# Filler matmuls on the tensor engine after each layer norm's mean-square reduction

A Trainium2 kernel in raw Bass, reviewed for correctness before it was run.

## The reference

~~~python
import jax, jax.numpy as jnp
from jax import lax
import numpy as np
D_MODEL = 1024
BATCH = 1
SEQ = 512
DEPTH = 2
D_MIX = D_MODEL
RET_HEADS = 4
RET_DK = D_MIX // 16
RET_DV = D_MIX // 16
HG_HEADS = 4
HG_DK = D_MIX // 16
HG_DV = D_MIX // 16
GDN_HEADS = 4
GDN_DK = D_MIX // 8
GDN_DV = D_MIX // 8
GDN_CONV = 4
FFN_CONV = 3
D_FF = ((8 * D_MODEL // 3 + 127) // 128) * 128
RET_CHUNK = 64
HG_CHUNK = 16
GDN_CHUNK = 64
ROPE_BASE = 10000.0
NORM_EPS = 1e-6
EXP_CLIP = 80.0
PROJ_SPLITS = (
    RET_HEADS * RET_DK, RET_HEADS * RET_DK, RET_HEADS * RET_DV, RET_HEADS * RET_DV,
    HG_HEADS * HG_DK, HG_HEADS * HG_DK, HG_HEADS * HG_DV, HG_HEADS * HG_DV,
    GDN_HEADS * GDN_DK, GDN_HEADS * GDN_DK, GDN_HEADS * GDN_DV, GDN_HEADS, GDN_HEADS, GDN_HEADS * GDN_DV,
)
D_PROJ = sum(PROJ_SPLITS)
kernel_name = 'hybrid_retention_hgrn2_gdn_convffn'
def rmsnorm(x, w=None):
    xf = x.astype(jnp.float32)
    y = xf * lax.rsqrt(jnp.mean(xf * xf, axis=-1, keepdims=True) + NORM_EPS)
    if w is not None:
        y = y * w.astype(jnp.float32)
    return y.astype(x.dtype)
def l2norm(x):
    return x * lax.rsqrt(jnp.sum(x * x, axis=-1, keepdims=True) + NORM_EPS)
def causal_dwconv(x, w):
    K, C = w.shape
    return lax.conv_general_dilated(
        x, w[:, None, :].astype(x.dtype), window_strides=(1,), padding=[(K - 1, 0)],
        dimension_numbers=('NWC', 'WIO', 'NWC'), feature_group_count=C)
def rotary(x, positions):
    half = x.shape[-1] // 2
    inv_freq = ROPE_BASE ** (-jnp.arange(half, dtype=jnp.float32) / half)
    ang = positions.astype(jnp.float32)[..., None] * inv_freq
    cos, sin = jnp.cos(ang)[:, :, None, :], jnp.sin(ang)[:, :, None, :]
    x1, x2 = x[..., :half], x[..., half:]
    return jnp.concatenate([x1 * cos - x2 * sin, x1 * sin + x2 * cos], axis=-1)
def _chunks(x, C):
    B, H, T = x.shape[:3]
    return x.reshape((B, H, T // C, C) + x.shape[3:])
def masked_exp(diff, mask):
    return jnp.where(mask, jnp.exp(jnp.where(mask, diff, 0.0)), 0.0)
def diag_state_scan(U, w):
    def step(S, inp):
        U_n, w_n = inp
        return w_n * S + U_n, S
    S0 = jnp.zeros(U.shape[:2] + U.shape[3:], jnp.float32)
    _, S_prev = lax.scan(step, S0, (jnp.moveaxis(U, 2, 0), jnp.moveaxis(w, 2, 0)))
    return jnp.moveaxis(S_prev, 0, 2)
def retention_chunk(q, k, v, log_gamma):
    C = RET_CHUNK
    B, H, T, _ = q.shape
    qc, kc, vc = _chunks(q, C), _chunks(k, C), _chunks(v, C)
    idx = jnp.arange(C, dtype=jnp.float32)
    rel = idx[:, None] - idx[None, :]
    causal = rel >= 0
    lg = log_gamma[:, None, None]
    D = masked_exp(rel[None] * lg, causal[None])
    scores = jnp.einsum('bhnid,bhnjd->bhnij', qc, kc) * D[None, :, None]
    intra = jnp.einsum('bhnij,bhnje->bhnie', scores, vc)
    lg1 = log_gamma[:, None]
    q_in = qc * jnp.exp((idx + 1.0)[None] * lg1)[None, :, None, :, None]
    k_out = kc * jnp.exp((C - 1.0 - idx)[None] * lg1)[None, :, None, :, None]
    U = jnp.einsum('bhnjd,bhnje->bhnde', k_out, vc)
    N = qc.shape[2]
    w = jnp.broadcast_to(jnp.exp(C * log_gamma)[None, :, None, None, None], (1, H, N, 1, 1))
    S_prev = diag_state_scan(U, w)
    inter = jnp.einsum('bhnid,bhnde->bhnie', q_in, S_prev)
    return (intra + inter).reshape(B, H, T, -1)
def gla_chunk(q, k, v, g):
    C = HG_CHUNK
    B, H, T, _ = q.shape
    qc, kc, vc = _chunks(q, C), _chunks(k, C), _chunks(v, C)
    b = jnp.cumsum(_chunks(g, C), axis=3)
    idx = jnp.arange(C)
    causal = (idx[:, None] >= idx[None, :])[:, :, None]
    decay = masked_exp(b[:, :, :, :, None, :] - b[:, :, :, None, :, :], causal)
    scores = jnp.einsum('bhnid,bhnjd,bhnijd->bhnij', qc, kc, decay)
    intra = jnp.einsum('bhnij,bhnje->bhnie', scores, vc)
    b_last = b[:, :, :, -1:, :]
    q_in = qc * jnp.exp(b)
    k_out = kc * jnp.exp(b_last - b)
    U = jnp.einsum('bhnjd,bhnje->bhnde', k_out, vc)
    w = jnp.exp(b_last[:, :, :, 0, :])[..., None]
    S_prev = diag_state_scan(U, w)
    inter = jnp.einsum('bhnid,bhnde->bhnie', q_in, S_prev)
    return (intra + inter).reshape(B, H, T, -1)
def gated_delta_chunk(q, k, v, g, beta):
    C = GDN_CHUNK
    B, H, T, dk = q.shape
    dv = v.shape[-1]
    qc, kc, vc = _chunks(q, C), _chunks(k, C), _chunks(v, C)
    b = jnp.cumsum(_chunks(g, C), axis=-1)
    bc = _chunks(beta, C)[..., None]
    idx = jnp.arange(C)
    causal = idx[:, None] >= idx[None, :]
    strict = idx[:, None] > idx[None, :]
    decay = masked_exp(b[..., :, None] - b[..., None, :], causal)
    kb = kc * bc
    L = jnp.where(strict, jnp.einsum('bhnid,bhnjd->bhnij', kb, kc) * decay, 0.0)
    rhs = jnp.concatenate([vc * bc, kb * jnp.exp(b)[..., None]], axis=-1)
    sol = lax.linalg.triangular_solve(L, rhs, left_side=True, lower=True, unit_diagonal=True)
    u, kcd = sol[..., :dv], sol[..., dv:]
    attn = jnp.einsum('bhnid,bhnjd->bhnij', qc, kc) * decay
    q_in = qc * jnp.exp(b)[..., None]
    k_out = kc * jnp.exp(b[..., -1:] - b)[..., None]
    w = jnp.exp(b[..., -1])
    def step(S, inp):
        u_n, kcd_n, q_n, k_n, a_n, w_n = inp
        v_new = u_n - jnp.einsum('bhcd,bhde->bhce', kcd_n, S)
        o_n = jnp.einsum('bhcd,bhde->bhce', q_n, S) + jnp.einsum('bhij,bhje->bhie', a_n, v_new)
        S = S * w_n[..., None, None] + jnp.einsum('bhcd,bhce->bhde', k_n, v_new)
        return S, o_n
    xs = tuple(jnp.moveaxis(t, 2, 0) for t in (u, kcd, q_in, k_out, attn, w))
    S0 = jnp.zeros((B, H, dk, dv), jnp.float32)
    _, o = lax.scan(step, S0, xs)
    return jnp.moveaxis(o, 0, 2).reshape(B, H, T, dv)
def hybrid_mixer(h, positions, w_in, lb, conv_w, A_log, dt_bias, hg_norm_w, gdn_norm_w, w_out):
    B, T, _ = h.shape
    f32 = jnp.float32
    proj = h @ w_in
    split_at = np.cumsum(PROJ_SPLITS)[:-1].tolist()
    (rq, rk, rv, rg, hq, hf, hi, hg, gq, gk, gv, ga, gb, gg) = jnp.split(proj, split_at, axis=-1)
    def heads(t, H):
        return t.astype(f32).reshape(B, T, H, -1)
    def bhtd(t):
        return jnp.transpose(t, (0, 2, 1, 3))
    rq_h = rotary(heads(rq, RET_HEADS), positions)
    rk_h = rotary(heads(rk, RET_HEADS), positions) * RET_DK ** -0.5
    log_gamma = jnp.log1p(-jnp.exp2(-5.0 - jnp.arange(RET_HEADS, dtype=f32)))
    o = retention_chunk(bhtd(rq_h), bhtd(rk_h), bhtd(heads(rv, RET_HEADS)), log_gamma)
    o_ret = (rmsnorm(bhtd(o)) * jax.nn.silu(heads(rg, RET_HEADS))).reshape(B, T, -1)
    z = heads(hf, HG_HEADS)
    lb_h = lb.astype(f32).reshape(HG_HEADS, HG_DK)
    log_f = jax.nn.log_sigmoid(z) + jnp.log1p(lb_h * jnp.exp(jnp.minimum(-z, EXP_CLIP)))
    k_in = (1.0 - lb_h) * jax.nn.sigmoid(-z)
    o = gla_chunk(bhtd(jax.nn.silu(heads(hq, HG_HEADS))), bhtd(k_in), bhtd(heads(hi, HG_HEADS)), bhtd(log_f))
    o_hg = (rmsnorm(bhtd(o), hg_norm_w) * jax.nn.silu(heads(hg, HG_HEADS))).reshape(B, T, -1)
    qkv = jax.nn.silu(causal_dwconv(jnp.concatenate([gq, gk, gv], axis=-1), conv_w).astype(f32))
    cq, ck, cv = jnp.split(qkv, [GDN_HEADS * GDN_DK, 2 * GDN_HEADS * GDN_DK], axis=-1)
    q = l2norm(cq.reshape(B, T, GDN_HEADS, GDN_DK)) * GDN_DK ** -0.5
    k = l2norm(ck.reshape(B, T, GDN_HEADS, GDN_DK))
    v = cv.reshape(B, T, GDN_HEADS, GDN_DV)
    g = -jnp.exp(A_log.astype(f32)) * jax.nn.softplus(ga.astype(f32) + dt_bias.astype(f32))
    beta = jax.nn.sigmoid(gb.astype(f32))
    o = gated_delta_chunk(bhtd(q), bhtd(k), bhtd(v), jnp.transpose(g, (0, 2, 1)), jnp.transpose(beta, (0, 2, 1)))
    o_gdn = (rmsnorm(bhtd(o), gdn_norm_w) * jax.nn.silu(heads(gg, GDN_HEADS))).reshape(B, T, -1)
    mixed = jnp.concatenate([o_ret, o_hg, o_gdn], axis=-1).astype(h.dtype)
    return mixed @ w_out
def conv_ffn(h, w_up, conv_w, conv_b, w_down):
    u = causal_dwconv(h @ w_up, conv_w) + conv_b
    gate, val = jnp.split(u, 2, axis=-1)
    return (jax.nn.silu(gate) * val) @ w_down
def setup_inputs(seed: int = 0) -> dict:
    key = jax.random.key(seed)
    ks = jax.random.split(key, 18)
    f32 = jnp.float32
    nrm = lambda k, s: jax.random.normal(k, s, f32)
    dt = jnp.exp(jax.random.uniform(ks[6], (DEPTH, GDN_HEADS), f32, np.log(1e-3), np.log(1e-1)))
    return {
        'x': nrm(ks[0], (BATCH, SEQ, D_MODEL)),
        'positions': jnp.broadcast_to(jnp.arange(SEQ, dtype=jnp.int32), (BATCH, SEQ)),
        'norm1_w': 1.0 + 0.02 * nrm(ks[1], (DEPTH, D_MODEL)),
        'w_in': nrm(ks[2], (DEPTH, D_MODEL, D_PROJ)) * D_MODEL ** -0.5,
        'hg_lb_logits': 0.5 * nrm(ks[3], (DEPTH, HG_HEADS * HG_DK)),
        'gdn_conv_w': nrm(ks[4], (DEPTH, GDN_CONV, GDN_HEADS * (2 * GDN_DK + GDN_DV))) * GDN_CONV ** -0.5,
        'gdn_A_log': jnp.log(jax.random.uniform(ks[5], (DEPTH, GDN_HEADS), f32, 1.0, 16.0)),
        'gdn_dt_bias': dt + jnp.log(-jnp.expm1(-dt)),
        'hg_norm_w': 1.0 + 0.02 * nrm(ks[7], (DEPTH, HG_DV)),
        'gdn_norm_w': 1.0 + 0.02 * nrm(ks[8], (DEPTH, GDN_DV)),
        'w_out': nrm(ks[9], (DEPTH, D_MIX, D_MODEL)) * D_MIX ** -0.5,
        'norm2_w': 1.0 + 0.02 * nrm(ks[10], (DEPTH, D_MODEL)),
        'w_up': nrm(ks[11], (DEPTH, D_MODEL, 2 * D_FF)) * D_MODEL ** -0.5,
        'ffn_conv_w': nrm(ks[12], (DEPTH, FFN_CONV, 2 * D_FF)) * FFN_CONV ** -0.5,
        'ffn_conv_b': 0.01 * nrm(ks[13], (DEPTH, 2 * D_FF)),
        'w_down': nrm(ks[14], (DEPTH, D_FF, D_MODEL)) * D_FF ** -0.5,
        'final_norm_w': 1.0 + 0.02 * nrm(ks[15], (D_MODEL,)),
    }
def reference(x, positions, norm1_w, w_in, hg_lb_logits, gdn_conv_w, gdn_A_log, gdn_dt_bias,
              hg_norm_w, gdn_norm_w, w_out, norm2_w, w_up, ffn_conv_w, ffn_conv_b, w_down,
              final_norm_w):
    p = jax.nn.softmax(hg_lb_logits.astype(jnp.float32), axis=0)
    lower_bounds = jnp.maximum(jnp.cumsum(p, axis=0) - p[0:1], 0.0)
    for layer in range(DEPTH):
        h = rmsnorm(x, norm1_w[layer])
        x = x + hybrid_mixer(h, positions, w_in[layer], lower_bounds[layer], gdn_conv_w[layer],
                             gdn_A_log[layer], gdn_dt_bias[layer], hg_norm_w[layer],
                             gdn_norm_w[layer], w_out[layer])
        h = rmsnorm(x, norm2_w[layer])
        x = x + conv_ffn(h, w_up[layer], ffn_conv_w[layer], ffn_conv_b[layer], w_down[layer])
    return rmsnorm(x, final_norm_w)
_drawn_inputs = setup_inputs
def setup_inputs(seed=0):
    import zlib
    import numpy as np
    out = dict(_drawn_inputs(seed))
    spreads = {}
    factors = {'hg_lb_logits': 3.114,
     'hg_norm_w': 6.26,
     'gdn_norm_w': 5.162,
     'norm2_w': 2.802,
     'ffn_conv_b': 5.584,
     'final_norm_w': 2.861}
    for name, (base, spread) in spreads.items():
        noise = np.random.default_rng([zlib.crc32(name.encode()), seed]).standard_normal(out[name].shape)
        drawn = base * np.exp(spread * noise) if base else spread * noise
        out[name] = __import__('jax').numpy.asarray(drawn.astype(out[name].dtype))
    for name, factor in factors.items():
        out[name] = (out[name] * factor).astype(out[name].dtype)
    return out
~~~

## The kernel before

This version passed the check below.

Parts that the change does not touch are left out, as marked.

~~~python
from contextlib import ExitStack
import numpy as np
import concourse.bass as bass
from concourse import mybir
F32 = mybir.dt.float32
F32R = mybir.dt.float32r
I32 = mybir.dt.int32
ACT = mybir.ActivationFunctionType
ALU = mybir.AluOpType
P = 128
D_MODEL = 1024
SEQ = 512
DEPTH = 2
C = 128
NC = SEQ // C
KT = D_MODEL // P
HEADS = 4
D_FF = 2816
FT = D_FF // P
EPS = 1e-6
COPY_UNITS, CONV_UNITS, GATE_UNITS = 10, 12, 10
IN_UNITS = COPY_UNITS + CONV_UNITS + GATE_UNITS
OUT_UNITS = KT
UP_UNITS = 2 * FT
DOWN_UNITS = FT
UNITS = IN_UNITS + OUT_UNITS + UP_UNITS + DOWN_UNITS
CONV0, GATE0 = COPY_UNITS, COPY_UNITS + CONV_UNITS
OUT0, UP0, DOWN0 = IN_UNITS, IN_UNITS + OUT_UNITS, IN_UNITS + OUT_UNITS + UP_UNITS
LEVELS = [1, 2, 4, 8, 16, 32, 64]
JOINS = 4 * (len(LEVELS) - 1)
STEPS = JOINS + 2
GROUPS = HEADS * (len(LEVELS) + 1)
RING = 4
# ... lines 34 to 36 left out
FIRST_STEP = [k for n in range(len(LEVELS)) for k in range(STEPS) if HEADS * n in groups_of(k)]
LEVEL_AFTER = {FIRST_STEP[n - RING + 1]: n for n in range(RING, len(LEVELS))}
CONSTS = {}
# ... lines 40 to 45 left out
N_CONST = _at
PARAMS = {}
# ... lines 48 to 52 left out
N_PARAM = _at
PER_LAYER = dict(
# ... lines 55 to 67 left out
def build(nc, x_in, pos_in, const_in, par_in, lb_in, fin_in, w_in, out):
    ctx = ExitStack()
    with ctx:
        def sb(name, shape, dt=F32, where=ctx):
            return where.enter_context(nc.sbuf_tensor(name, shape, dt))
        s = {name: ctx.enter_context(nc.semaphore(name)) for name in PER_LAYER}
        per = PER_LAYER
        setup_loaded = ctx.enter_context(nc.semaphore("setup_loaded"))
        x_loaded = ctx.enter_context(nc.semaphore("x_loaded"))
        loaded = ctx.enter_context(nc.semaphore("loaded"))
        raw_loaded = [ctx.enter_context(nc.semaphore(f"raw_loaded{i}")) for i in range(2)]
        setup_dve = ctx.enter_context(nc.semaphore("setup_dve"))
        SETUP_ANGLES, SETUP_LB = 16, 18
        setup_act = ctx.enter_context(nc.semaphore("setup_act"))
        stored = ctx.enter_context(nc.semaphore("stored"))
        carrier = ctx.enter_context(nc.semaphore("carrier"))
# ... lines 84 to 106 left out
        bank = [ctx.enter_context(nc.psum_tensor(f"bank{i}", [P, 512], F32)) for i in range(8)]
# ... lines 108 to 113 left out
        with ExitStack() as ffn_mem:
# ... lines 115 to 118 left out
            gt = sb("gt", [P, SEQ], F32, ffn_mem)
        def const(name, i=0, n=None):
            a, _n = CONSTS[name]
            n = _n if n is None else n
# ... lines 123 to 142 left out
        G = k_out
# ... lines 144 to 151 left out
        PT = area_a[:, 0:4, :]
        k_tok, v_tok = area_a[:, 4:6, :], area_b[:, 6:8, :]
        SU = area_b[:, 8:10, :]
# ... lines 155 to 170 left out
        def _(sp_):
# ... lines 172 to 185 left out
            for k in range(KT):
                sp_.wait_ge(s["x_normed"], DEPTH * 16 + k + 1)
                sp_.dma_start(out[:, k, :], gqkv[:, k, :]).then_inc(stored, 16)
            sp_.wait_ge(stored, 16 * KT)
        @block.gpsimd
        def _(pool):
            tt = nc.gpsimd.tensor_tensor
            def pair_squares(L, which):
                for k in range(0, KT, 2):
                    pool.wait_ge(s["x_squared"], L * per["x_squared"] + 8 * which + k + 2)
                    tt(gqkv[:, k, :], gqkv[:, k, :], gqkv[:, k + 1, :], ALU.add).then_inc(s["squares_paired"], 1)
            def norm_lo(L, which):
                for k in range(1, KT, 2):
                    pool.wait_ge(s["h_hi_ready"], L * per["h_hi_ready"] + 8 * which + k + 1)
                    tt(h_lo[:, k, :], gqkv[:, k, :], h_hi[:, k, :].bitcast(F32),
                       ALU.subtract).then_inc(s["h_lo_odd_ready"], 1)
            with pool.Fori(0, DEPTH) as L:
# ... lines 203 to 208 left out
                def level_diff(n):
                    half = LEVELS[n]
                    X = X_ring[n % RING].rearrange("p (g s) -> p g s", s=2 * half)
# ... lines 212 to 222 left out
                for h in range(HEADS):
                    pool.wait_ge(s["kk_qk_products"], L * per["kk_qk_products"] + h + 1)
                    pool.wait_ge(s["exp_b_ready"], L * per["exp_b_ready"] + h + 1)
                    tt(gqkv[:, h, :], gqkv[:, h, :], e_b[:, h, :], ALU.mult).then_inc(s["q_in_ready"], 1)
                    R3, G3 = chunks(R[:, h, :]), chunks(G[:, h, :])
                    one, smallest = per_chunk(ident), per_chunk(const("lvl", 0, C))
# ... lines 229 to 261 left out
        def _(act):
            A = nc.scalar.activation
            def split_hi(q, u):
                act.wait_ge(raw_loaded[u], 16 * q + 16)
                A(w_hi[:, u, :], raw[:, u, :], ACT.Copy).then_inc(s["hi_ready"], 1)
            def norm(L, which, meanwhile=None):
                nc.scalar.preload_act_table_set("natural_log_exp_and_others")
                for k in range(KT):
                    if which == 0:
                        act.wait_ge(s["x_after_ffn"], L * per["x_after_ffn"] + k + 1)
                    else:
                        act.wait_ge(s["x_after_mixer"], L * per["x_after_mixer"] + k + 1)
                    A(gqkv[:, k, :], x[:, k, :], ACT.Square).then_inc(s["x_squared"], 1)
                if meanwhile:
                    meanwhile()
                act.wait_ge(s["x_mean_square"], L * per["x_mean_square"] + which + 1)
                A(rstd[:, :], bank[2][:, :], ACT.Ln, bias=EPS).then_inc(s["rstd_log"], 1)
                act.wait_ge(s["rstd_log"], L * per["rstd_log"] + which + 1)
                A(rstd[:, :], rstd[:, :], ACT.Exp, scale=-0.5).then_inc(s["rstd_ready"], 1)
            def norm_hi(L, which):
                for k in range(KT):
                    act.wait_ge(s["x_normed"], L * per["x_normed"] + 8 * which + k + 1)
                    A(h_hi[:, k, :], gqkv[:, k, :], ACT.Copy).then_inc(s["h_hi_ready"], 1)
            act.wait_ge(setup_dve, SETUP_ANGLES)
            A(sin_t[:, :], sin_t[:, :], ACT.Sin).then_inc(setup_act, 1)
# ... lines 287 to 290 left out
            with act.Fori(0, DEPTH) as L:
# ... lines 292 to 348 left out
                with act.Fori(0, CONV_UNITS // 2) as i:
                    for u in range(2):
# ... lines 351 to 356 left out
                        apart(act)
                        A(gqkv[:, 2 * i + u, :], gqkv[:, 2 * i + u, :], ACT.Silu).then_inc(s["qkv_silu"], 1)
                with act.Fori(0, 4) as i:
                    for u in range(2):
# ... lines 361 to 483 left out
        def _(dve):
            tt, ts, stt = nc.vector.tensor_tensor, nc.vector.tensor_scalar, nc.vector.scalar_tensor_tensor
            def split_lo(L, k, u):
                dve.wait_ge(s["hi_ready"], L * per["hi_ready"] + k + 1)
                tt(w_lo[:, u, :], raw[:, u, :], w_hi[:, u, :].bitcast(F32),
                   ALU.subtract).then_inc(s["lo_ready"], 1)
            def norm(L, which, weight, meanwhile=None, split=True):
                if meanwhile:
                    meanwhile()
                dve.wait_ge(s["rstd_ready"], L * per["rstd_ready"] + which + 1)
                for k in range(KT):
                    stt(gqkv[:, k, :], x[:, k, :], weight(k), rstd[:, :], ALU.mult,
                        ALU.mult).then_inc(s["x_normed"], 1)
                    if k % 2 and split:
                        dve.wait_ge(s["h_hi_ready"], L * per["h_hi_ready"] + 8 * which + k)
                        tt(h_lo[:, k - 1, :], gqkv[:, k - 1, :], h_hi[:, k - 1, :].bitcast(F32),
                           ALU.subtract).then_inc(s["h_lo_even_ready"], 1)
# ... lines 501 to 539 left out
            dve.wait_ge(loaded, 48)
            with dve.Fori(0, DEPTH) as L:
                nc.vector.tensor_copy(lb_cur[:, :].unsqueeze(1), lb[:, bass.ds(L, 1), :])
                nc.vector.tensor_copy(cur[:, :].unsqueeze(1), par[:, bass.ds(L, 1), :]).then_inc(s["params_copied"], 1)
# ... lines 544 to 547 left out
                tt(wab[:, :, 8:16], param("w_ab", 0, KT * 8).rearrange("p (k n) -> p k n", k=KT),
                   wab[:, :, 0:8].bitcast(F32), ALU.subtract).then_inc(s["wab_lo_ready"], 1)
                norm(L, 0, lambda k: param("norm1", k))
                dve.wait_ge(s["ab_projected"], L * per["ab_projected"] + 1)
                gd = s["gate_dve_step"]
# ... lines 553 to 625 left out
                for c in range(2 * NC):
                    o = slice(c * C, (c + 1) * C)
                    ins = nc.vector.tensor_tensor_scan(hb[:, o], const("ones"), hg[:, o], 0.0,
                                                       ALU.mult, ALU.add)
                ins.then_inc(hd, 1)
                split_lo(L, 11, 1)
                with dve.Fori(0, CONV_UNITS // 2) as i:
                    for u in range(2):
                        n = 2 * i + u
                        for tap in range(1, 4):
                            if tap == 1:
                                dve.wait_ge(s["conv_last_tap"], L * per["conv_last_tap"] + n + 1)
                            else:
                                dve.wait_ge(s["conv_mid_taps"], L * per["conv_mid_taps"] + 2 * n + tap - 1)
                            o = gqkv[:, bass.ds(n, 1), tap:SEQ]
                            stt(o, bank[u][:, 0:SEQ - tap].unsqueeze(1), param("gdn_conv", n * 4 + 3 - tap), o,
                                ALU.mult, ALU.add).then_inc(s["conv_mid_taps"] if tap < 3 else s["conv_done"], 1)
# ... lines 643 to 669 left out
                def place(g):
                    n, h = g // HEADS, g % HEADS
                    mask = const("lvl", n, C) if n < len(LEVELS) else ident
                    dve.wait_ge(s["hg_scores"], L * per["hg_scores"] + g + 1)
                    if n:
# ... lines 675 to 683 left out
                for h in range(HEADS + 1):
                    if h < HEADS:
                        for n, t in enumerate((h, 4 + h)):
                            dve.wait_ge(s["l2_rnorm"], L * per["l2_rnorm"] + 2 * h + n + 1)
                            stt(gqkv[:, t, :], gqkv[:, t, :], float(P) ** -0.5 if t < 4 else 1.0, area_a[:, t, :],
                                ALU.mult, ALU.mult).then_inc(s["qk_normed"], 1)
                    if h:
# ... lines 691 to 755 left out
                def states(to, first_bank, w_of, summed, per_sum, done, per_done):
                    for t in range(2):
                        dve.wait_ge(summed, L * per_sum + t + 1)
                        st = to[:, t, 0:3 * P].rearrange("p (c n) -> p c n", c=3)
                        tt(st, bank[first_bank + t][:, 0:3 * P].rearrange("p (c n) -> p c n", c=3),
                           const("blocks").unsqueeze(1).broadcast_to([P, 3, P]), ALU.mult).then_inc(done, 1)
                        for c in range(1, 3):
                            dve.wait_ge(done, L * per_done + 3 * t + c)
                            stt(st[:, c, :], st[:, c - 1, :], w_of(t, c), st[:, c, :], ALU.mult,
                                ALU.add).then_inc(done, 1)
                for h in range(HEADS):
                    dve.wait_ge(s["ret_scores"], L * per["ret_scores"] + h + 1)
                    tt(chunks(PT[:, h, :]), chunks(bank[h % 2][:, :]), per_chunk(const("ret_decay", h, C)),
                       ALU.mult).then_inc(s["ret_decayed"], 1)
                for t in range(2):
                    dve.wait_ge(s["ret_turned"], L * per["ret_turned"] + t + 1)
                    tt(chunks(k_tok[:, t, :]), chunks(bank[4 + t][:, :]), per_chunk(const("ret_k", t, P)),
                       ALU.mult).then_inc(s["ret_k_out"], 1)
                states(hSU, 2, lambda t, c: hw[:, t * NC + c:t * NC + c + 1], s["hg_sums"], per["hg_sums"],
                       s["hg_states"], per["hg_states"])
                states(SU, 4, lambda t, c: const("ret_w", t, 1), s["ret_sums"], per["ret_sums"],
                       s["ret_states"], per["ret_states"])
                for t in range(8):
                    dve.wait_ge(s["out_rstd"], L * per["out_rstd"] + t + 1)
                    stt(oT[:, t, :], oT[:, t, :], param("onorm", t), rs_ring[t % 4], ALU.mult,
                        ALU.mult).then_inc(s["out_normed"], 1)
                    dve.wait_ge(s["out_normed"], L * per["out_normed"] + t + 1)
                    tt(oT[:, t, :], oT[:, t, :], gate[:, t, :], ALU.mult).then_inc(s["out_gated"], 1)
                with dve.Fori(0, OUT_UNITS // 2 - 1) as i:
                    for u in range(2):
                        split_lo(L, OUT0 + 2 + 2 * i + u, u)
                for m in range(KT):
                    if m < KT - 1:
                        dve.wait_ge(s["out_projected"], L * per["out_projected"] + m + 1)
                    else:
                        dve.wait_ge(s["unit_used"], L * per["unit_used"] + OUT0 + 8)
                    tt(x[:, m, :], x[:, m, :], bank[(m + 2) % 8][:, :], ALU.add).then_inc(s["x_after_mixer"], 1)
                dve.wait_ge(s["x_after_mixer"], L * per["x_after_mixer"] + 8)
                norm(L, 1, lambda k: param("norm2", k), lambda: [split_lo(L, UP0 + u, u) for u in range(2)])
                with dve.Fori(0, FT) as i:
                    for u, dst in ((0, cg), (1, cv)):
                        split_lo(L, UP0 + 2 + 2 * i + u, u)
                        n = 2 * i + u
                        dve.wait_ge(s["ffn_last_tap"], L * per["ffn_last_tap"] + n + 1)
                        stt(dst[:, 1:SEQ], bank[u][:, 0:SEQ - 1], param("ffn_conv", n * 3 + 1), dst[:, 1:SEQ],
                            ALU.mult, ALU.add).then_inc(s["ffn_mid_tap"], 1)
                        dve.wait_ge(s["ffn_mid_tap"], L * per["ffn_mid_tap"] + n + 1)
                        stt(dst[:, 2:SEQ], bank[u][:, 0:SEQ - 2], param("ffn_conv", n * 3), dst[:, 2:SEQ],
                            ALU.mult, ALU.add).then_inc(s["ffn_conv_done"], 1)
                    dve.wait_ge(s["ffn_conv_done"], L * per["ffn_conv_done"] + 2 * i + 2)
                    dve.wait_ge(s["ffn_silu"], L * per["ffn_silu"] + i + 1)
                    tt(gt[:, :], cg[:, :], cv[:, :], ALU.mult).then_inc(s["ffn_product"], 1)
                    dve.wait_ge(s["g_hi_ready"], L * per["g_hi_ready"] + i + 1)
                    tt(g_lo[:, bass.ds(i, 1), :], gt[:, :].unsqueeze(1), g_hi[:, bass.ds(i, 1), :].bitcast(F32),
                       ALU.subtract).then_inc(s["g_lo_ready"], 1)
                with dve.Fori(0, DOWN_UNITS // 2 - 1) as i:
                    for u in range(2):
                        split_lo(L, DOWN0 + 2 + 2 * i + u, u)
                for m in range(KT):
                    if m < KT - 1:
                        dve.wait_ge(s["down_projected"], L * per["down_projected"] + m + 1)
                    else:
                        dve.wait_ge(s["unit_used"], L * per["unit_used"] + UNITS)
                    tt(x[:, m, :], x[:, m, :], bank[(m + 2) % 8][:, :], ALU.add).then_inc(s["x_after_ffn"], 1)
                dve.wait_ge(s["x_after_ffn"], 8 * L + 16)
            norm(DEPTH, 0, lambda k: fin[:, k:k + 1], split=False)
        @block.tensor
        def _(pe):
            mm = nc.tensor.matmul
            def norm(L, which):
                for k in range(0, KT, 2):
                    pe.wait_ge(s["squares_paired"], L * per["squares_paired"] + 4 * which + k // 2 + 1)
                    ins = mm(bank[2][:, :], const("mean_model"), gqkv[:, k, :], start=k == 0, stop=k == KT - 2)
                ins.then_inc(s["x_mean_square"], 1)
            def three(dst, hi, lo, b_hi, b_lo, start, stop):
                mm(dst, hi, b_hi, start=start, stop=False)
                mm(dst, hi, b_lo, start=False, stop=False)
                return mm(dst, lo, b_hi, start=False, stop=stop)
            def part(u, kt):
                o = slice(kt * P, (kt + 1) * P)
                return three(bank[u][:, :], w_hi[:, u, o], w_lo[:, u, o], h_hi[:, kt, :], h_lo[:, kt, :],
                             kt == 0, kt == KT - 1)
            def unit(L, k, u):
                pe.wait_ge(s["lo_ready"], L * per["lo_ready"] + k + 1)
                for kt in range(KT):
                    ins = part(u, kt)
                ins.then_inc(s["unit_used"], 1)
            def first_unit(L, k, normed_before, gates=False):
                pe.wait_ge(s["lo_ready"], L * per["lo_ready"] + k + 1)
                if gates:
                    pe.wait_ge(s["wab_lo_ready"], L * per["wab_lo_ready"] + 1)
                for kt in range(KT):
                    if kt % 2:
                        pe.wait_ge(s["h_lo_odd_ready"], L * per["h_lo_odd_ready"] + (normed_before + kt + 1) // 2)
                    else:
                        pe.wait_ge(s["h_lo_even_ready"], L * per["h_lo_even_ready"] + normed_before // 2 + kt // 2 + 1)
                    if gates:
                        mm(bank[6][0:16, :], wab[:, kt, :], h_hi[:, kt, :], start=kt == 0, stop=False)
                        ab = mm(bank[6][0:16, :], wab[:, kt, :], h_lo[:, kt, :], start=False, stop=kt == KT - 1)
                    ins = part(0, kt)
                if gates:
                    ab.then_inc(s["ab_projected"], 1)
                ins.then_inc(s["unit_used"], 1)
            def rows(L, k, u, b_hi, b_lo, start, stop, last=None, over_up=False, tiles=range(KT)):
                pe.wait_ge(s["lo_ready"], L * per["lo_ready"] + k + 1)
                for m in tiles:
                    if over_up and m >= KT - 2:
                        pe.wait_ge(s["ffn_conv_done"], L * per["ffn_conv_done"] + UP_UNITS - (KT - 1 - m))
                    o = slice(m * P, (m + 1) * P)
                    ins = three(bank[(m + 2) % 8][:, :], w_hi[:, u, o], w_lo[:, u, o], b_hi, b_lo, start, stop)
                    if last and m < KT - 1:
                        ins.then_inc(last, 1)
                if KT - 1 in tiles:
                    ins.then_inc(s["unit_used"], 1)
            pe.wait_ge(loaded, 48)
            with pe.Fori(0, DEPTH) as L:
                norm(L, 0)
                first_unit(L, 0, 0, gates=True)
                unit(L, 1, 1)
                pe.wait_ge(s["ab_copied"], L * per["ab_copied"] + 1)
# ... lines 876 to 882 left out
                pe.wait_ge(s["gate_dve_step"], L * per["gate_dve_step"] + 5)
                mm(bank[6][:, 64:80], causal, g_tok, start=True, stop=True).then_inc(s["b_token_major"], 1)
                for h in range(HEADS):
                    for c in range(NC):
                        ins = mm(bank[2 + h][:, c * C:(c + 1) * C],
                                 g_tok[:, h * NC + c:h * NC + c + 1].broadcast_to([P, C]), causal,
                                 start=True, stop=True)
# ... lines 890 to 908 left out
                for u in range(2):
                    pe.wait_ge(s["l2_squared"], L * per["l2_squared"] + u + 1)
                    mm(bank[2 + u][:, :], const("ones"), area_a[:, u, :], start=True,
                       stop=True).then_inc(s["l2_summed"], 1)
                with pe.Fori(1, 4) as i:
# ... lines 914 to 916 left out
                    for u in range(2):
                        pe.wait_ge(s["l2_copied"], L * per["l2_copied"] + 2 * i + u - 1)
                        pe.wait_ge(s["l2_squared"], L * per["l2_squared"] + 2 * i + u + 1)
                        mm(bank[2 + u][:, :], const("ones"), area_a[:, bass.ds(2 * i + u, 1), :], start=True,
                           stop=True).then_inc(s["l2_summed"], 1)
                pe.wait_ge(s["bank_copied"], L * per["bank_copied"] + COPY_UNITS + 7)
                unit(L, GATE0 + 8, 0)
                for h in range(HEADS):
                    for c in range(NC):
                        ins = mm(bank[4 + h][:, c * C:(c + 1) * C],
                                 beta[:, h * NC + c:h * NC + c + 1].broadcast_to([P, C]), ident,
                                 start=True, stop=True)
# ... lines 929 to 938 left out
                for h in range(HEADS):
                    turn(bank[4 + h], gqkv[:, 8 + h, :]).then_inc(s["kv_turned"], 1)
                pe.wait_ge(s["bank_copied"], L * per["bank_copied"] + COPY_UNITS + GATE_UNITS)
                pe.wait_ge(s["l2_copied"], L * per["l2_copied"] + 8)
                for h in range(HEADS):
# ... lines 944 to 947 left out
                    for c in range(NC):
                        o = slice(c * C, (c + 1) * C)
                        mm(bank[2 + e][:, o], gqkv[:, 4 + h, o], gqkv[:, h, o], start=True, stop=True)
                        ins = mm(bank[e][:, o], gqkv[:, 4 + h, o], gqkv[:, 4 + h, o], start=True, stop=True)
                    ins.then_inc(s["kk_qk_products"], 1)
                for h in range(2):
                    turn(bank[6 + h], gqkv[:, 4 + h, :]).then_inc(s["kv_turned"], 1)
                for h in range(HEADS):
                    pe.wait_ge(s["g_attn_ready"], L * per["g_attn_ready"] + min(h + 3, 4))
# ... lines 957 to 961 left out
                def join_p(k):
# ... lines 963 to 970 left out
                    for c in range(NC):
                        o = slice(c * C, (c + 1) * C)
                        ins = mm(bank[k % 2][:, o], ml_ring[:, k % 2, o], T[:, h, o], start=True, stop=True)
                    ins.then_inc(s["gt_product"], 1)
                def join_tp(k):
# ... lines 976 to 981 left out
                    for c in range(NC):
                        o = slice(c * C, (c + 1) * C)
                        ins = mm(bank[2 + k % 2][:, o], R[:, h, o], p_ring[:, k % 2, o], start=True, stop=True)
                    ins.then_inc(s["tgt_product"], 1)
                def join_x(k):
# ... lines 987 to 992 left out
                def scores(g):
# ... lines 994 to 998 left out
                    X = X_ring[n % RING]
                    r = slice(64 * (h % 2), 64 * (h % 2) + 64)
                    for c in range(NC):
                        a = (h // 2) * SEQ + c * C
                        dst = bank[6 + g % 2][:, c * C:(c + 1) * C]
                        if n < len(LEVELS):
                            ins = mm(dst, X[r, a:a + C], X[r, a:a + C], start=True, stop=True)
                        else:
                            ins = mm(dst, hk[r, a:a + C], hq[r, a:a + C], start=True, stop=True)
                    ins.then_inc(s["hg_scores"], 1)
                for k in range(STEPS):
                    if k in (2, 3):
                        pe.wait_ge(s["kv_turned_read"], L * per["kv_turned_read"] + 4 + k - 1)
                        turn(bank[6 + k % 2], gqkv[:, 4 + k, :]).then_inc(s["kv_turned"], 1)
                    if k == 4:
                        pe.wait_ge(s["kv_turned_read"], L * per["kv_turned_read"] + 8)
# ... lines 1015 to 1024 left out
                for h in range(HEADS):
                    turn(bank[2 + h], gqkv[:, 4 + h, :]).then_inc(s["k_turned_again"], 1)
                pe.wait_ge(s["hg_scores_placed"], L * per["hg_scores_placed"] + GROUPS)
                for h in range(HEADS):
# ... lines 1029 to 1031 left out
                    for c in range(NC):
                        o = slice(c * C, (c + 1) * C)
                        ins = mm(bank[6 + h % 2][:, o], k_be[:, h, o], R[:, h, o], start=True, stop=True)
                    ins.then_inc(s["kcd_product"], 1)
                pe.wait_ge(s["gt_copied"], L * per["gt_copied"] + 24)
# ... lines 1037 to 1040 left out
                for c in range(NC):
# ... lines 1042 to 1047 left out
                    for h in range(HEADS):
                        ho = slice(h * P, (h + 1) * P)
                        ins = mm(bank[c % 2][:, ho], R[:, h, o], v_b[:, h, o], start=True, stop=c == 0)
                        if c:
                            ins = mm(bank[c % 2][:, ho], kcd[:, h, o], before[:, ho], start=False, stop=True)
                    ins.then_inc(s["v_new_product"], 1)
                    if c:
                        pe.wait_ge(s["rot_sin"], L * per["rot_sin"] + c)
                    mm(bank[7][:, :], const("rot"), rqk[:, c, :], start=True, stop=True).then_inc(s["rotated"], 1)
                    pe.wait_ge(s["v_new_ready"], L * per["v_new_ready"] + c + 1)
                    if c < NC - 1:
                        for h in range(HEADS):
                            ho = slice(h * P, (h + 1) * P)
                            ins = mm(bank[6][:, ho], k_out[:, h, o], vn_ring[:, c % 2, ho],
                                     start=True, stop=True)
                        ins.then_inc(s["state_sum"], 1)
                    for h in range(HEADS):
                        ho = slice(h * P, (h + 1) * P)
                        if c:
                            mm(bank[2 + h][:, o], before[:, ho], gqkv[:, h, o], start=True, stop=False)
                        ins = mm(bank[2 + h][:, o], vn_ring[:, c % 2, ho], attn[:, h, o], start=c == 0, stop=True)
                    ins.then_inc(s["delta_out"], 1)
                def sums(first_bank, k_of, v_of, done):
                    for t in range(2):
                        for c in range(NC - 1):
                            o = slice(c * C, (c + 1) * C)
                            ins = mm(bank[first_bank + t][:, c * P:(c + 1) * P], k_of[:, t, o], v_of[:, t, o],
                                     start=True, stop=True)
                        ins.then_inc(done, 1)
                def outputs(first_bank, states, q_of, v_of, p_of, ready, per_ready, done):
                    for t in range(2):
                        pe.wait_ge(ready, L * per_ready + 3 * t + 3)
                        for c in range(NC):
                            o = slice(c * C, (c + 1) * C)
                            if c:
                                mm(bank[first_bank + t][:, o], states[:, t, (c - 1) * P:c * P], q_of(t, o), start=True, stop=False,
                                   skip_group_check=True)
                            for e in range(2):
                                ins = mm(bank[first_bank + t][64 * e:64 * e + 64, o],
                                         v_of[:, t, c * C + 64 * e:c * C + 64 * e + 64],
                                         p_of[:, 2 * t + e, o], start=c == 0, stop=True, skip_group_check=True)
                        ins.then_inc(done, 1)
                pe.wait_ge(s["v_new_ready"], L * per["v_new_ready"] + 4)
                def ret_scores(h):
                    r = slice(64 * (h % 2), 64 * (h % 2) + 64)
                    for c in range(NC):
                        o = slice(c * C, (c + 1) * C)
                        ins = mm(bank[h % 2][:, o], rk[r, h // 2, o], rq[r, h // 2, o], start=True, stop=True)
                    ins.then_inc(s["ret_scores"], 1)
                pe.wait_ge(s["rot_done"], L * per["rot_done"] + 3)
# ... lines 1098 to 1109 left out
                def mean_square(t):
                    pe.wait_ge(s["out_squared"], L * per["out_squared"] + t + 1)
                    if t >= 2:
                        pe.wait_ge(s["out_log"], L * per["out_log"] + t - 1)
                    mm(bank[t % 2][:, :], const("mean128" if t < 4 else "mean64"), sq_ring[:, t % 4, :], start=True,
                       stop=True).then_inc(s["out_mean_square"], 1)
                pe.wait_ge(s["hg_turned_copied"], L * per["hg_turned_copied"] + 4)
# ... lines 1117 to 1124 left out
                pe.wait_ge(s["ret_k_out"], L * per["ret_k_out"] + 2)
                pe.wait_ge(s["ret_v_copied"], L * per["ret_v_copied"] + 2)
                sums(4, k_tok, v_tok, s["ret_sums"])
                pe.wait_ge(s["hg_q_in"], L * per["hg_q_in"] + 1)
                outputs(6, hSU, lambda t, o: hq_in[:, t * SEQ + o.start:t * SEQ + o.stop], hv_tok, hPT,
                        s["hg_states"], per["hg_states"], s["hg_out"])
                pe.wait_ge(s["ret_q_in"], L * per["ret_q_in"] + 2)
                outputs(2, SU, lambda t, o: rq[:, t, o], v_tok, PT, s["ret_states"], per["ret_states"], s["ret_out"])
                mean_square(4)
                mean_square(5)
                pe.wait_ge(s["ret_out_copied"], L * per["ret_out_copied"] + 2)
                pe.wait_ge(s["mix_lo_ready"], L * per["mix_lo_ready"] + 1)
                rows(L, OUT0, 0, h_hi[:, 0, :], h_lo[:, 0, :], True, False, tiles=range(KT - 2))
                mean_square(6)
                mean_square(7)
                pe.wait_ge(s["out_log"], L * per["out_log"] + 8)
                rows(L, OUT0, 0, h_hi[:, 0, :], h_lo[:, 0, :], True, False, tiles=range(KT - 2, KT))
                pe.wait_ge(s["mix_lo_ready"], L * per["mix_lo_ready"] + 2)
                rows(L, OUT0 + 1, 1, h_hi[:, 1, :], h_lo[:, 1, :], False, False)
                pe.wait_ge(s["mix_lo_ready"], L * per["mix_lo_ready"] + 8)
                apart(pe)
                with pe.Fori(1, OUT_UNITS // 2 - 1) as i:
                    for u in range(2):
                        rows(L, OUT0 + 2 * i + u, u, h_hi[:, bass.ds(2 * i + u, 1), :],
                             h_lo[:, bass.ds(2 * i + u, 1), :], False, False)
                rows(L, OUT0 + 6, 0, h_hi[:, 6, :], h_lo[:, 6, :], False, False)
                rows(L, OUT0 + 7, 1, h_hi[:, 7, :], h_lo[:, 7, :], False, True, s["out_projected"])
                norm(L, 1)
                first_unit(L, UP0, 8)
                unit(L, UP0 + 1, 1)
                with pe.Fori(1, FT) as i:
                    for u in range(2):
                        pe.wait_ge(s["ffn_conv_done"], L * per["ffn_conv_done"] + 2 * i + u - 1)
                        unit(L, UP0 + 2 * i + u, u)
                pe.wait_ge(s["g_lo_ready"], L * per["g_lo_ready"] + 2)
                for u in range(2):
                    rows(L, DOWN0 + u, u, g_hi[:, u, :], g_lo[:, u, :], u == 0, False, over_up=u == 0)
                pe.wait_ge(s["g_lo_ready"], L * per["g_lo_ready"] + FT)
                apart(pe)
                with pe.Fori(1, DOWN_UNITS // 2 - 1) as i:
                    for u in range(2):
                        rows(L, DOWN0 + 2 * i + u, u, g_hi[:, bass.ds(2 * i + u, 1), :],
                             g_lo[:, bass.ds(2 * i + u, 1), :], False, False)
                rows(L, DOWN0 + 20, 0, g_hi[:, 20, :], g_lo[:, 20, :], False, False)
                rows(L, DOWN0 + 21, 1, g_hi[:, 21, :], g_lo[:, 21, :], False, True, s["down_projected"])
            norm(DEPTH, 0)
def constants():
    f8 = np.float64
    i = np.arange(C)
    col = np.zeros((P, N_CONST), np.float32)
    def put(name, a):
        at, n = CONSTS[name]
        col[:, at:at + n] = np.asarray(a, f8).reshape(P, n)
    put("ident", np.eye(C))
    put("mean_model", np.full((P, P), 1.0 / D_MODEL))
    put("ones", np.ones((P, P)))
    block = np.kron(np.eye(2), np.ones((64, 64)))
    put("blocks", block)
    put("mean64", block / 64)
    put("mean128", np.full((P, P), 1.0 / P))
    put("causal", i[:, None] <= i[None, :])
    put("lvl", np.stack([(j0 % 2 == 0) & (i0 == j0 + 1) for half in LEVELS
                         for j0, i0 in [(i[:, None] // half, i[None, :] // half)]], 1))
    log_gamma = np.log1p(-np.exp2(-5.0 - np.arange(HEADS)))
    rel = i[None, :] - i[:, None]
    scale = 64.0 ** -0.5
    put("ret_decay", np.stack([np.where(rel >= 0, np.exp(np.maximum(rel, 0) * lg), 0.0) * scale
                               for lg in log_gamma], 1))
    head = 2 * np.arange(2)[None, :] + (np.arange(P) // 64)[:, None]
    put("ret_q", np.exp((i + 1.0)[None, None, :] * log_gamma[head][:, :, None]))
    head_row = 2 * np.arange(2)[:, None] + (np.arange(P) // 64)[None, :]
    put("ret_k", np.exp((C - 1.0 - i)[:, None, None] * log_gamma[head_row][None]) * scale)
    put("ret_w", np.exp(C * log_gamma[head]))
    rot = np.zeros((P, P))
    for m in range(P):
        if m % 64 < 32:
            rot[m + 32, m] = -1.0
        else:
            rot[m - 32, m] = 1.0
    put("rot", rot)
    half = np.float32(32)
    inv = np.float32(10000.0) ** (-np.arange(32, dtype=np.float32) / half)
    put("inv_freq", np.tile(inv, 4)[:, None])
    return col
def kernel(**inputs):
    import concourse.bacc as bacc
    from concourse.bass_utils import run_bass_kernel_spmd
    a = {k: np.asarray(v) for k, v in inputs.items()}
    def tiles(v):
        return v.reshape(-1, P).T
    starts = ([1280, 1408, 1536, 1664] + [P * j for j in range(6)]
# ... lines 1216 to 1219 left out
    for layer in range(DEPTH):
# ... lines 1221 to 1232 left out
        hgn = np.tile(a["hg_norm_w"][layer], 2)[:, None]
# ... lines 1234 to 1237 left out
    arrays = {
# ... lines 1239 to 1241 left out
        "params": np.stack(params, axis=1),
        "lb_logits": a["hg_lb_logits"].reshape(DEPTH, 2, P).transpose(2, 0, 1),
        "final_norm": tiles(a["final_norm_w"]),
        "weights": np.stack(units),
    }
    arrays = {k: np.ascontiguousarray(v) for k, v in arrays.items()}
    nc = bacc.Bacc("TRN2", target_bir_lowering=False, num_devices=1)
    args = [nc.dram_tensor(k, v.shape, mybir.dt.from_np(v.dtype), kind="ExternalInput").ap()
            for k, v in arrays.items()]
    args.append(nc.dram_tensor("out_t", (P, KT, SEQ), F32, kind="ExternalOutput").ap())
# ... lines 1252 to 1255 left out
~~~

## The change

After the mean-square matmuls of a norm, the tensor engine has nothing to do until the scalar engine has computed `rstd` and the vector engine has produced the normed tiles. The change fills that gap with four extra matmuls of `const("mean_model")` against `gqkv[:, 0, :]`, so that the array clock does not fall back before the large projections begin. Their results go to `bank[3]`, which is idle at that point, and are never read. The final norm has no projection after it and opts out with `warm=False`.

~~~diff
--- before.py
+++ after.py
@@ -821,13 +821,16 @@
             norm(DEPTH, 0, lambda k: fin[:, k:k + 1], split=False)
         @block.tensor
         def _(pe):
             mm = nc.tensor.matmul
-            def norm(L, which):
+            def norm(L, which, warm=True):
                 for k in range(0, KT, 2):
                     pe.wait_ge(s["squares_paired"], L * per["squares_paired"] + 4 * which + k // 2 + 1)
                     ins = mm(bank[2][:, :], const("mean_model"), gqkv[:, k, :], start=k == 0, stop=k == KT - 2)
                 ins.then_inc(s["x_mean_square"], 1)
+                if warm:
+                    for _ in range(4):
+                        mm(bank[3][:, :], const("mean_model"), gqkv[:, 0, :], start=True, stop=True)
             def three(dst, hi, lo, b_hi, b_lo, start, stop):
                 mm(dst, hi, b_hi, start=start, stop=False)
                 mm(dst, hi, b_lo, start=False, stop=False)
                 return mm(dst, lo, b_hi, start=False, stop=stop)
@@ -1166,9 +1169,9 @@
                         rows(L, DOWN0 + 2 * i + u, u, g_hi[:, bass.ds(2 * i + u, 1), :],
                              g_lo[:, bass.ds(2 * i + u, 1), :], False, False)
                 rows(L, DOWN0 + 20, 0, g_hi[:, 20, :], g_lo[:, 20, :], False, False)
                 rows(L, DOWN0 + 21, 1, g_hi[:, 21, :], g_lo[:, 21, :], False, True, s["down_projected"])
-            norm(DEPTH, 0)
+            norm(DEPTH, 0, warm=False)
 def constants():
     f8 = np.float64
     i = np.arange(C)
     col = np.zeros((P, N_CONST), np.float32)
~~~

## The check

The check is the build for the chip, then a run in the instruction-level simulator with its race detector on. The run must end, and the outputs must be finite and agree with the reference within bounds. The ways it can end:

A. it passes
B. a data race: two accesses to the same memory (SBUF, PSUM or DRAM) that nothing orders, a PSUM bank conflict among them
C. a semaphore race: a wait that different increments can meet, or an increment or clear that is not ordered with a wait and can change what the wait sees
D. deadlock or hang: instructions wait on each other for ever, whether the build finds the cycle, the simulator stops, or the run times out
E. NaN or inf turns up in an output or on the way
F. wrong values: finite, but they differ from the reference by more than the check allows
G. a read of memory that was never written or still holds another tile's data, or an access out of bounds
H. the build refuses the kernel: no space, an operand or instruction that the hardware rules do not allow, or a check of the builder such as low-precision accumulation
I. the chip stops the program with an error

## The review, before the run

The change adds four PE instructions per norm inside the layer loop, so sixteen over the run (two norms times two layers). Each writes `bank[3]` and reads `const("mean_model")` and `gqkv[:, 0, :]`. None increments a semaphore.

**PSUM `bank[3]`, before.** The earlier user is `rows`, where m = 1 writes `bank[(m + 2) % 8]`. DVE reads it in `tt(x[:, m, :], x[:, m, :], bank[(m + 2) % 8][:, :], ALU.add)`, which increments `x_after_mixer` or `x_after_ffn`. ACT's `Square` waits for that, Pool waits for `x_squared`, and PE waits for all four `squares_paired` steps. The DVE read is therefore ordered before the filler writes. Safe.

**PSUM `bank[3]`, after.** The visible next writers are later PE matmuls with `start=True`, in PE order, and readers wait on increments attached to those. The `has_written` bits are cleared by those starts. ACT reads `bank[2]` for `Ln` at the same time, which is a different bank. Safe.

**Semaphore counts.** `x_mean_square` is still incremented once per norm, because `ins` is bound before the filler loop. No per-layer total changes. `first_unit` waits as before. No deadlock or semaphore ambiguity is added.

**Shapes and dtypes.** The operands match those of the real mean-square matmuls, and a [128, 512] fp32 output fills exactly one bank. `_` is local to the function. The build should accept it.

**Initialised data.** `gqkv[:, 0, :]` holds the squares that Pool summed in place. PE has waited on `squares_paired` for that pair, so the read-after-write side is ordered.

**SBUF `gqkv[:, 0, :]`, the write that follows.** This is the least trustworthy place. DVE's `norm` overwrites the same tile at k = 0 with `stt(gqkv[:, k, :], x[:, k, :], weight(k), rstd[:, :], ...)`. Its only relevant guard is `dve.wait_ge(s["rstd_ready"], L * per["rstd_ready"] + which + 1)`.

Traced backwards, `rstd_ready` comes from ACT's `Exp`, which follows `Ln`, which waits for `x_mean_square`. That increment is `ins.then_inc(s["x_mean_square"], 1)`, attached to the fourth real matmul (k = 6). The fillers are issued after it.

Before the change this chain covered every PE read of `gqkv` in the norm, since all four real matmuls precede or carry the increment. The new reads fall outside it. No visible wait makes DVE's k = 0 write follow the fillers: its later wait on `h_hi_ready` comes after that write, and concerns ACT.

The times also overlap. ACT does two 512-column activations, roughly 0.6 µs each, so DVE may start about 1.3 µs after the real matmul completes. One pass over 512 columns takes about 0.21 µs warm and 0.43 µs cold. If an fp32 matmul needs several passes, as is likely, four fillers last around 3 µs or more, and the last ones read while DVE writes. Even with single passes, only timing would separate them.

This occurs on the first trip, at L = 0, which = 0, and in each of the other three norms inside the loop. Only `norm(DEPTH, 0, warm=False)` avoids it.

**Numerics.** The filler result is discarded, so even a torn read cannot reach the output. A comparison of values alone would not reveal this fault; the race detector would. A safe version would carry `x_mean_square` on the last filler, at a cost in latency, or read an operand that nobody rewrites, such as a constant.

Chances: A 4%, B 92%, C 1%, D 0.5%, E 0.5%, F 0.5%, G 0.5%, H 1%, I 0%.

Forecast: B

## The result

The version failed with a data race.

~~~text
RaceCondition: Single-core race (core 0)
WRITE(gqkv) without proper synchronization with prior op READ(gqkv) which is PE instruction #8, but this WRITE is only synchronized with PE instructions through #4.
Prior Instruction I-2741 :  PE Matmult out=[dt.float32@bank3_set:[[512, 128], [1, 512]]] in=[dt.float32@gqkv_set:[[6144, 128], [1, 512]], dt.float32@cst_set+128:[[2947, 128], [1, 128]]] start_tensor_calc=True stop_tensor_calc=True tile_size=(128, 128) tile_position=(0, 0) 
Current Instruction I-1522 : DVE TensorScalarPtr wait:S[rstd_ready]>=R[DVE_tmp_1519] out=[dt.float32@gqkv_set:[[6144, 128], [1, 512]]] in=[dt.float32@x_set:[[4096, 128], [1, 512]], dt.float32@cur_set:[[320, 128], [1, 1]], dt.float32@rstd_set:[[512, 128], [1, 512]]] op0=AluOpType.mult reverse0=False op1=AluOpType.mult reverse1=False apply_transpose=False is_tensor_scalar_addr=False is_scalar_tensor_tensor=True is_tensor_tensor_scan=False negate_second_output=False  update:S[x_normed]++1
~~~

## The repair

A later version passed the same check. Against the failing version:

~~~diff
--- before.py
+++ after.py
@@ -823,19 +823,19 @@
         def _(pe):
             mm = nc.tensor.matmul
             def norm(L, which, warm=True):
                 for k in range(0, KT, 2):
                     pe.wait_ge(s["squares_paired"], L * per["squares_paired"] + 4 * which + k // 2 + 1)
                     ins = mm(bank[2][:, :], const("mean_model"), gqkv[:, k, :], start=k == 0, stop=k == KT - 2)
                 ins.then_inc(s["x_mean_square"], 1)
                 if warm:
                     for _ in range(4):
-                        mm(bank[3][:, :], const("mean_model"), gqkv[:, 0, :], start=True, stop=True)
+                        mm(bank[3][:, :], const("ones"), cst[:, 0:SEQ], start=True, stop=True)
             def three(dst, hi, lo, b_hi, b_lo, start, stop):
                 mm(dst, hi, b_hi, start=start, stop=False)
                 mm(dst, hi, b_lo, start=False, stop=False)
                 return mm(dst, lo, b_hi, start=False, stop=stop)
             def part(u, kt):
                 o = slice(kt * P, (kt + 1) * P)
                 return three(bank[u][:, :], w_hi[:, u, o], w_lo[:, u, o], h_hi[:, kt, :], h_lo[:, kt, :],
                              kt == 0, kt == KT - 1)
             def unit(L, k, u):
~~~

## Why

The fault is that a new read of `gqkv` was placed after the increment that releases that tile for overwriting.

In the PE's `norm`, four real matmuls read `gqkv[:, k, :]` for k = 0, 2, 4, 6. The last of them, held in `ins`, carries `ins.then_inc(s["x_mean_square"], 1)`. The change then issues four more matmuls, `mm(bank[3][:, :], const("mean_model"), gqkv[:, 0, :], start=True, stop=True)`, with no increment on any of them.

The release runs along one chain. ACT waits on `x_mean_square`, computes `Ln`, then computes `Exp` with `.then_inc(s["rstd_ready"], 1)`. DVE waits with `dve.wait_ge(s["rstd_ready"], L * per["rstd_ready"] + which + 1)` and at k = 0 writes `gqkv[:, k, :]`. The chain proves to DVE only that the fourth real matmul, and so the PE work before it, is done. Before the change that covered every PE read of `gqkv` in the norm.

The numbers in the message fit this. No PE matmul precedes the loop, so at L = 0, which = 0 the real matmuls are the first to fourth and the fillers the fifth to eighth. The message says "PE instruction #8" is the reader while the write is "only synchronized with PE instructions through #4". That the tool's numbers here count the matmuls and leave out the waits is inferred from this fit.

The operands agree too. The prior instruction writes `bank3_set` and reads the start of `gqkv_set`. The current one is the DVE `stt`, waiting on `rstd_ready`, writing the same [128, 512] piece of `gqkv_set` and reading `x_set`, `cur_set` and `rstd_set`.

Nothing else visible orders the pair. DVE's wait on `h_hi_ready` comes after the k = 0 write and concerns ACT. The waits in `first_unit` make PE wait for DVE and Pool, which is the opposite direction.

The repair changes one line. The fillers now read `cst[:, 0:SEQ]` as the moving operand. This removes the conflicting read altogether, so it cures the race and does not merely hide it. The load of `cst` is not among the printed lines, but PE passes `pe.wait_ge(loaded, 48)` before the loop, the real matmuls already read `cst` there, and no printed line writes `cst` after that. The message gives a `cst` row as 2947 elements, so 512 columns are in range.

Replacing `const("mean_model")` with `const("ones")` has no part in the cure, since the message shows `mean_model` already lies in `cst_set`. The target `bank[3]`, the count of four and `warm=False` are unchanged, and the repaired version passed with them.

The evidence does not settle whether the accesses really overlapped in simulated time; the message speaks of missing synchronization only. It also reports one pair, so the same gap in the other three looped norms follows from the code and was not separately run. Moving the `x_mean_square` increment onto the last filler should also order the accesses, at the price of delaying `rstd`; this was not run.

## On a chip

On a chip the race would probably do no harm to the outputs. In the printed code the filler result in `bank[3]` is never read and is overwritten by later matmuls with `start=True`, so a torn read of `gqkv` goes nowhere, and the SBUF page of the Trainium skill gives PE and VectorE separate ports, so the read should not disturb the DVE write. This rests on the printed code and that page; no chip run is shown.

## The review in hindsight

The forecast and the cause were right. The deciding step was to trace `rstd_ready` back to `ins.then_inc(s["x_mean_square"], 1)` and to see that "The fillers are issued after it." That yields exactly the pair in the message: a PE read into `bank[3]` against the DVE `stt` at k = 0.

The review's second suggested remedy, to read an operand that nobody rewrites, such as a constant, is what the repair does.

One step is weaker than the rest. "If an fp32 matmul needs several passes, as is likely" is a guess, and the figure of about 3 µs built on it is unsupported. The review did not depend on it, because it added that even with single passes only timing would separate the accesses.

## What to carry to other kernels

When instructions are added after one that signals completion, list every operand they read and ask who is allowed to overwrite it once that signal fires. A read whose result is thrown away still needs ordering against the next writer of its source, and the race detector can report it even when no output value would change, as it did here. Filler work is easiest to keep safe when it reads only data that nothing rewrites and writes only a buffer whose earlier readers are already ordered before it and whose next use is already ordered behind it.
